# A change to a kernel

A Trainium2 kernel in Tile. Each change is traced through the code before it is run; then its result is given, and at the end why.

## The inputs

From the reference program:

~~~python
D_MODEL = 1024
BATCH = 1
SEQ = 256
DEPTH = 1
HEAD_DIM = 64
ROPE_THETA = 10000.0
RMS_EPS = 1e-6
Q_BLOCK = 128
A_HEADS = 8
A_KV_HEADS = 2
IDX_HEADS = 4
IDX_DIM = 64
TOPK_MAX = 256
B_PATTERNS = ((128, 1), (512, 4), (2048, 16))
B_N_GROUPS = 3
B_HEADS = 8
MEM_LEN = 256
M_HEADS = 4
M_HEAD_DIM = 128
BRANCH_WIDTH = 512
N_BRANCHES = 3
MOE_GROUPS = 4
EXPERTS_PER_GROUP = 4
N_EXPERTS = 16
MOE_TOPK = 2
EXPERT_HIDDEN = 512
IN_SPLITS = (512, 128, 128, 256, 64, 4, 1536, 1536, 1536, 512)
IN_WIDTH = 6212
DEPTH_2 = 2
CHUNK = 64
EPS = 1e-6
A_HEADS_2 = D_MODEL // 128
A_DK = 64
A_DV = 64
B_HEADS_2 = D_MODEL // 128
B_DH = 64
C_DH = 64
C_DV = 2 * C_DH
C_HEADS = D_MODEL // C_DV
N_GROUPS = 4
EXPERTS_PER_GROUP_2 = 8
TOP_K_IN_GROUP = 2
D_EXPERT = D_MODEL // 2
N_EVEN = (DEPTH_2 + 1) // 2
N_ODD = DEPTH_2 // 2
EVEN_IN = sum(_EVEN_COLS)
EVEN_SPLITS = tuple(int(c) for c in np.cumsum(_EVEN_COLS)[:-1])
EVEN_OUT = A_HEADS_2 * A_DV + B_HEADS_2 * B_DH
def setup_inputs(seed=0):
    out = dict(first_inputs(seed))
    for name, value in second_inputs(seed + 1).items():
        if name != "x":
            out[name + "_2"] = value
    return out
def setup_inputs(seed=0):
    import zlib
    import numpy as np
    out = dict(_drawn_inputs(seed))
    spreads = {}
    factors = {'g_mem': 7.676,
     'b_group': 4.673,
     'b_sub': 13.22,
     'hgrn_out_norm_2': 2.913,
     'fox_q_norm_2': 4.097,
     'fox_k_norm_2': 5.473,
     'diff_q_norm_2': 3.128,
     'diff_k_norm_2': 2.743,
     'diff_lambda_q1_2': 49.171,
     'diff_lambda_k1_2': 26.229,
     'diff_subln_2': 3.009,
     'diff_lambda_q2_2': 8.0,
     'diff_lambda_k2_2': 8.0,
     'g_ffn': 3.895}
    for name, (base, spread) in spreads.items():
        noise = np.random.default_rng([zlib.crc32(name.encode()), seed]).standard_normal(out[name].shape)
        drawn = base * np.exp(spread * noise) if base else spread * noise
        out[name] = jnp.asarray(drawn.astype(out[name].dtype))
    for name, factor in factors.items():
        out[name] = (out[name] * factor).astype(out[name].dtype)
    return out
~~~

## The kernel

This version passes the check below. Parts that the changes do not touch are left out, as marked.

~~~python
import math
from contextlib import ExitStack
import numpy as np
import concourse.bass as bass
import concourse.tile as tile
from concourse import mybir
from concourse._compat import with_exitstack
F32 = mybir.dt.float32
F32R = mybir.dt.float32r
I32 = mybir.dt.int32
U32 = mybir.dt.uint32
AF = mybir.ActivationFunctionType
OP = mybir.AluOpType
AX = mybir.AxisListType
PSUM = bass.MemoryType.PSUM
T = 256
D = 1024
EPS = 1e-6
NEG = -1.0e30
TAKEN = -3.0e38
PI = math.pi
STG = 2
CAP1 = 64
CAP2 = 32
LAMBDA_INIT = 0.8 - 0.6 * math.exp(-0.3 * 1)
def _constants():
# ... lines 27 to 34 left out
    cols["caus"] = caus
    chunk = np.zeros((128, 256))
    chunk[:, 128:] = np.where(p[None, :] // 64 <= p[:, None] // 64, 0.0, NEG)
    cols["chunk"] = chunk
    cols["iota1"] = np.broadcast_to(np.arange(1, 65)[None, :], (128, 64))
    cols["iotae"] = np.broadcast_to(np.arange(32)[None, :], (128, 32))
    half = 32
    inv = (10000.0 ** (-np.arange(half) / half)).astype(np.float32)
    pos = np.arange(T, dtype=np.float32)
    ang = (pos[:, None] * inv[None, :]).astype(np.float32)
    c, sn = np.cos(ang.astype(np.float64)), np.sin(ang.astype(np.float64))
    for t in range(2):
        cols["cos%d" % t] = c[t * 128:(t + 1) * 128]
        cols["sin%d" % t] = sn[t * 128:(t + 1) * 128]
        cols["nsin%d" % t] = -sn[t * 128:(t + 1) * 128]
    cols["inv"] = np.broadcast_to(inv[None, :], (128, half))
    cols["end"] = np.zeros((128, 0))
    back = (128 + p)[:, None] - k[None, :]
    m = []
    for w, d in ((128, 1), (512, 4), (2048, 16)):
        ok = (back >= 0) & (back <= w) & (back % d == 0)
        m.append(np.where(ok, 0.0, NEG))
    cols["dil"] = np.concatenate(m, axis=1)
    lev = []
    s, t = p[:, None], p[None, :]
    for m in (64, 32, 16, 8, 4, 2, 1):
        lev.append((s // (2 * m) == t // (2 * m)) & (s % (2 * m) < m) & (t % (2 * m) >= m))
    lev.append(s == t)
    cols["lev"] = np.concatenate([x.astype(np.float64) for x in lev], axis=1)
    off, parts, at = {}, [], 0
    for n, v in cols.items():
        v = np.asarray(v, dtype=np.float32)
        off[n] = (at, v.shape[1])
        parts.append(v)
        at += v.shape[1]
    return np.ascontiguousarray(np.concatenate(parts, axis=1)), off
CONST, COFF = _constants()
def shaped(x, shape, off=0):
    v = x[:shape[0], off:off + int(np.prod(shape[1:]))]
    if len(shape) == 3:
        v = v.rearrange("p (a b) -> p a b", a=shape[1])
    elif len(shape) == 4:
        v = v.rearrange("p (a b c) -> p a b c", a=shape[1], b=shape[2])
    return v
def flat(x):
    return x.rearrange("p a b -> p (a b)") if len(x.shape) == 3 else x
class Ring:
    def __init__(self, core, words, slots=1, dtype=F32, name="ring"):
        self.pieces, self.at = [], 0
        for _ in range(slots):
            x = core.t("w", [128, 4096], name=name, dtype=dtype)
            self.pieces += [x[:, o:o + words] for o in range(0, 4096 - words + 1, words)]
    def get(self, shape):
        x = self.pieces[self.at % len(self.pieces)]
        self.at += 1
        return shaped(x, shape)
def rows_bcast(ap, off, n, parts=128):
    return bass.AP(tensor=ap.tensor, offset=ap.offset + off, ap=[[0, parts], [1, n]])
class Core:
    def __init__(self, ctx, tc, a):
        self.tc, self.nc, self.a = tc, tc.nc, a
        pool = lambda n, **kw: ctx.enter_context(tc.tile_pool(name=n, bufs=1, **kw))
        self.sb = pool("sb")
        self.pp = pool("pp", space=PSUM)
        self.c = {}
        self.cst = a["cst"]
    SB = {"w": (4096, 10), "s2": (512, 7), "s1": (256, 7), "s0": (64, 20), "h": (2048, 1)}
    def t(self, tag, shape, name=None, dtype=F32):
        n = int(np.prod(shape[1:]))
        size, bufs = self.SB[tag]
        assert n <= size, (tag, shape)
        x = self.sb.tile([128, size], dtype, name=name or tag, tag=tag, bufs=bufs)
        return shaped(x, shape)
    PSB = {"mm": (512, 3), "tr": (512, 2), "at": (512, 2), "pv": (512, 1)}
    def ps(self, tag, shape, name=None):
        n = int(np.prod(shape[1:]))
        size, bufs = self.PSB[tag]
        assert n <= size, (tag, shape)
        x = self.pp.tile([128, size], F32, name=name or tag, tag=tag, bufs=bufs)
        return shaped(x, shape)
    def load_const(self, name, dst):
        o, w = COFF[name]
        self.nc.gpsimd.dma_start(dst, self.cst[:, o:o + w])
        self.c[name] = dst
    def wload(self, src, k=8):
        f = src.shape[-1]
        x = self.t("w", [128, k, f], name="w")
        self.nc.sync.dma_start(x, src.rearrange("(p k) f -> p k f", k=k))
        return x
    def rstd(self, ss, n, width=1):
        nc = self.nc
        r = self.t("s0", [128, width], name="rstd")
        nc.scalar.activation(r, ss, AF.Sqrt, bias=self.eps1, scale=1.0 / n)
        nc.vector.reciprocal(r, r)
        return r
    def stats(self, h):
        ss = self.t("s0", [128, 2], name="ss")
        for t in range(2):
            junk = self.work.get([128, D])
            self.nc.scalar.activation(junk, flat(h[t]), AF.Square, accum_out=ss[:, t:t + 1])
        return self.rstd(ss, float(D), 2)
    def tposed(self, src, dst, t, gain=None, engine=0):
        nc = self.nc
        n = src.shape[1]
        for k0 in range(0, n, 4):
            m = min(4, n - k0)
            p = self.ps("tr", [128, m, 128])
            for k in range(m):
                nc.tensor.transpose(p[:, k, :], src[:, k0 + k, :], self.c["ident"])
            d = dst[:, k0:k0 + m, t * 128:(t + 1) * 128]
            if gain is not None:
                nc.vector.tensor_tensor(d, p, gain[:, k0:k0 + m, None].to_broadcast([128, m, 128]), op=OP.mult)
            elif (k0 // 4 + engine) % 2:
                nc.vector.tensor_copy(d, p)
            else:
                nc.scalar.activation(d, p, AF.Copy)
    def split(self, hl, src, at):
        nc = self.nc
        hi, lo = at(hl[0]), at(hl[1])
        nc.scalar.activation(hi, src, AF.Copy)
        nc.vector.tensor_tensor(lo, src, hi.bitcast(F32), op=OP.subtract)
    def pair(self, n, x=None, off=0, name="pair"):
        if x is None:
            x = self.t("w", [128, 4096], name=name, dtype=F32R)
        return [shaped(x, [128, n, T], off), shaped(x, [128, n, T], off + n * T)]
    def tpair(self, src, hl, t, gain=None):
        nc = self.nc
        n = src.shape[1]
        for k0 in range(0, n, 4):
            m = min(4, n - k0)
            p = self.ps("tr", [128, m, 128])
            for k in range(m):
                nc.tensor.transpose(p[:, k, :], src[:, k0 + k, :], self.c["ident"])
            if gain is not None:
                x = self.t("s2", [128, m, 128], name="tg")
                nc.vector.tensor_tensor(x, p, gain[:, k0:k0 + m, None].to_broadcast([128, m, 128]), op=OP.mult)
                p = x
            self.split(hl, p, lambda d: d[:, k0:k0 + m, t * 128:(t + 1) * 128])
    def rows_pair(self, h, gain, name="nT"):
        hl = self.pair(8, name=name)
        for t in range(2):
            self.tpair(h[t], hl, t, gain=gain)
        return hl
    def parts(self, w, j, c0, n):
        hl = [self.stage.get([128, n]) for _ in range(2)]
        self.split(hl, w[:, j, c0:c0 + n], lambda d: d)
        return hl
    def proj(self, xhl, w, n, c0=0):
        k = w.shape[1]
        p = [self.ps("mm", [128, n]) for _ in range(2)]
        for j in range(k):
            wh, wl = self.parts(w, j, c0, n)
            for t in range(2):
                xh, xl = (x[:, j, t * 128:(t + 1) * 128] for x in xhl)
                nc = self.nc
                nc.tensor.matmul(p[t], xh, wh, start=(j == 0), stop=False)
                nc.tensor.matmul(p[t], xl, wh, start=False, stop=False)
                nc.tensor.matmul(p[t], xh, wl, start=False, stop=(j == k - 1))
        return p
    def proj_t(self, xhl, w):
        nc = self.nc
        p = [self.ps("mm", [128, 2, T]) for _ in range(2)]
        for j in range(8):
            wh, wl = self.parts(w, j, 0, 512)
            for c in range(4):
                o = p[c // 2][:, c % 2, :]
                ch, cl = wh[:, c * 128:(c + 1) * 128], wl[:, c * 128:(c + 1) * 128]
                nc.tensor.matmul(o, ch, xhl[0][:, j, :], start=(j == 0 and c % 2 == 0), stop=False, skip_group_check=True)
                nc.tensor.matmul(o, ch, xhl[1][:, j, :], start=False, stop=False, skip_group_check=True)
                nc.tensor.matmul(o, cl, xhl[0][:, j, :], start=False, stop=(j == 7), skip_group_check=True)
        return p
    def rope(self, src, nh, cos, sin, nsin, r=None):
        nc = self.nc
        s3 = src.rearrange("p (h d) -> p h d", d=32)
        s4 = src.rearrange("p (h two d) -> p h two d", two=2, d=32)
        a = self.t("s2", [128, nh * 64], name="ra")
        b = self.t("s2", [128, nh * 64], name="rb")
        b4 = b.rearrange("p (h two d) -> p h two d", two=2, d=32)
        def mul(out, x, w, m):
            w = w[:, None, :].to_broadcast([128, m, 32])
            if r is None:
                nc.vector.tensor_tensor(out, x, w, op=OP.mult)
            else:
                nc.vector.scalar_tensor_tensor(out, x, r, w, op0=OP.mult, op1=OP.mult)
        mul(a.rearrange("p (h d) -> p h d", d=32), s3, cos, 2 * nh)
        mul(b4[:, :, 0, :], s4[:, :, 1, :], nsin, nh)
        mul(b4[:, :, 1, :], s4[:, :, 0, :], sin, nh)
        nc.vector.tensor_tensor(a, a, b, op=OP.add)
        return a
    def transpose_p(self, P, nblk):
        nc = self.nc
# ... lines 226 to 236 left out
    def addmax(self, out, ps, mask, mx, first=TAKEN):
        self.nc.vector.tensor_tensor_reduce(out, ps, mask, 1.0, first, OP.add, OP.max, mx)
    def out_scaled(self, pv, r, dst, H, dh, k):
        m = dh // k
        self.nc.vector.tensor_tensor(
            dst.rearrange("t k (h m) -> t h m k", h=H),
            pv.rearrange("t h (m k) -> t h m k", k=k),
            r[:, :, None, None].to_broadcast([128, H, m, k]), op=OP.mult)
    def mixer1(self, h):
        nc, a = self.nc, self.a
        W = a["w_in"][0]
        self.stage = Ring(self, 512, STG, dtype=F32R, name="stage")
        self.work = Ring(self, 1024, name="work")
        nT = self.rows_pair(h, self.par["g_mix"])
        rs = self.stats(h)
# ... lines 252 to 256 left out
        slot = self.t("w", [128, 4096], name="qkv")
# ... lines 258 to 301 left out
        for dst, c0, src in ((mqT, None, nT), (kmT, 0, memT)):
# ... lines 303 to 309 left out
        for t in range(2):
# ... lines 311 to 316 left out
            for g in range(2):
                ps = self.pair_logits(aqT, akT, t, nk, lambda c: 2 * g + c, lambda c: g)
                P = self.work.get([128, 4, nk])
# ... lines 320 to 327 left out
                PT = self.transpose_p(P.rearrange("p a b -> p (a b)"), 4 * (t + 1))
# ... lines 329 to 340 left out
        for t in range(2):
            y = self.ps("pv", [128, 4, 128], name="pv")
            sm = self.t("s0", [128, 4], name="sm")
            P = self.work.get([128, 4, 256])
            for g in range(2):
                ps = self.ps("at", [128, 2, 256])
# ... lines 347 to 352 left out
                for c in range(2):
                    hh = 2 * g + c
                    nc.scalar.activation(P[:, hh, :], ps[:, c, :], AF.Exp, bias=nm[:, c:c + 1], scale=rq[:, t:t + 1],
                                         accum_out=sm[:, hh:hh + 1])
            PT = self.transpose_p(P.rearrange("p a b -> p (a b)"), 8)
# ... lines 358 to 365 left out
        bkT = self.t("w", [128, 12, T], name="bkT")
        for base, dst in ((1092, bqT), (2628, bkT), (4164, None)):
            for g in range(3):
                p = self.proj(nT, self.wload(W[:, base + g * 512:base + (g + 1) * 512]), 512)
                for t in range(2):
                    if dst is None:
                        nc.scalar.activation(bv[:, t, g * 512:(g + 1) * 512], p[t], AF.Copy, scale=rs[:, t:t + 1])
                    else:
                        self.tposed(blk(self.rope(p[t], 8, *cs(t), rs[:, t:t + 1])), dst[:, 4 * g:4 * g + 4], t)
        for t in range(2):
            nk = 128 * (t + 1)
            mask = dil if t else shaped(dil, [128, 3, 256])[:, :, 128:256]
            sm = self.t("s0", [128, 8], name="sm")
            y = self.ps("pv", [128, 8, 64], name="pv")
            for hh in range(8):
                i = hh % 2
                P = self.work.get([128, 3 * nk])
                mx = self.t("s0", [128, 1], name="mx1")
                for n, gs in enumerate(((0, 1), (2,)) if t else ((0, 1, 2),)):
                    ps = self.ps("at", [128, len(gs) * nk])
                    for x, g in enumerate(gs):
                        nc.tensor.matmul(ps[:, x * nk:(x + 1) * nk],
                                         bqT[i * 64:(i + 1) * 64, 4 * g + hh // 2, t * 128:(t + 1) * 128],
                                         bkT[i * 64:(i + 1) * 64, 4 * g + hh // 2, 0:nk], start=True, stop=True)
                    if t:
                        cols = slice(gs[0] * nk, (gs[-1] + 1) * nk)
                        self.addmax(P[:, cols], ps, mask[:, cols], mx, mx if n else TAKEN)
                    else:
                        g3 = lambda x: x.rearrange("p (g k) -> p g k", g=3)
                        self.addmax(g3(P), g3(ps), mask, mx)
                nc.vector.tensor_scalar(mx, mx, -0.125, None, op0=OP.mult)
                nc.scalar.activation(P, P, AF.Exp, bias=mx, scale=0.125, accum_out=sm[:, hh:hh + 1])
                PT = self.transpose_p(P, 3 * (t + 1))
                for g in range(3):
# ... lines 400 to 410 left out
        for i in (0, 2, 1):
            for nb in range(2):
                c0 = i * D + nb * 512
                bg = self.t("s2", [128, 512], name="bg")
                nc.gpsimd.dma_start(bg, rows_bcast(a["b_gate"], c0, 512))
                p = self.proj(nT, self.wload(a["w_gate"][0][:, c0:c0 + 512]), 512)
                for t in range(2):
                    gt = gate[:, t, nb * 512:(nb + 1) * 512]
                    nc.vector.scalar_tensor_tensor(gt, p[t], rs[:, t:t + 1], bg, op0=OP.mult, op1=OP.add)
                    nc.scalar.activation(gt, gt, AF.Tanh, scale=0.5)
                    nc.vector.tensor_scalar(gt, gt, 0.5, 0.5, op0=OP.mult, op1=OP.add)
            wb = self.wload(a["w_branch"][0, i], k=4)
            if i == 0:
                pr = self.t("w", [128, 4096], name="yhl", dtype=F32R)
            hl = self.pair(4, pr, 2048 * (i % 2))
            self.split(hl, yT[i], lambda d: d)
            for nb in range(2):
                p = self.proj(hl, wb, 512, c0=nb * 512)
                for t in range(2):
                    m = merged[:, t, :, nb * 64:(nb + 1) * 64]
                    p3 = p[t].rearrange("t (p k) -> t k p", k=8)
                    g3 = gate[:, t, nb * 512:(nb + 1) * 512].rearrange("t (p k) -> t k p", k=8)
                    if i == 0:
                        nc.vector.tensor_tensor(m, p3, g3, op=OP.mult)
                    else:
                        x = self.t("s2", [128, 8, 64], name="gx")
                        nc.vector.tensor_tensor(x, p3, g3, op=OP.mult)
                        nc.gpsimd.tensor_tensor(m, m, x, op=OP.add)
        mT = self.pair(8, name="mT")
        for t in range(2):
            self.tpair(merged[:, t], mT, t)
        self.out_proj(mT, a["w_out"][0], h)
    def pair_logits(self, qT, kT, t, nk, qc, kc):
        ps = [self.ps("at", [128, 2, nk]) for _ in range(2)]
        for c in range(2):
            for i in range(2):
                self.nc.tensor.matmul(ps[i][:, c, :], qT[i * 64:(i + 1) * 64, qc(c), t * 128:(t + 1) * 128],
                                      kT[i * 64:(i + 1) * 64, kc(c), 0:nk], start=True, stop=True)
        return ps
    def out_proj(self, xhl, w_ap, h):
        for nb in range(2):
            p = self.proj(xhl, self.wload(w_ap[:, nb * 512:(nb + 1) * 512]), 512)
            for t in range(2):
                s = h[t][:, :, nb * 64:(nb + 1) * 64]
                self.nc.vector.tensor_tensor(s, p[t].rearrange("t (p k) -> t k p", k=8), s, op=OP.add)
    def select_keys(self, iqT, ikT, iw, t, nk, caus):
        nc = self.nc
        ps = self.pair_logits(iqT, ikT, t, nk, lambda c: c, lambda c: 0)
        rl = self.work.get([128, 4, nk])
        for i in range(2):
            nc.scalar.activation(rl[:, 2 * i:2 * i + 2, :], ps[i], AF.Relu, scale=0.0625)
        sc = self.t("s1", [128, nk], name="score")
        order = (0, 2, 1, 3)
        for n, slot in enumerate(order):
            s = rl[:, slot, :]
            wcol = iw[:, t, n:n + 1]
            nc.vector.scalar_tensor_tensor(sc, s, wcol, caus if n == 0 else sc, op0=OP.mult, op1=OP.add)
        for r in range(8):
            v8 = self.t("s0", [128, 8], name="v8")
# ... lines 470 to 473 left out
        nc.vector.tensor_tensor(sel, sel, caus, op=OP.add)
        return sel
    def mixer2(self, h):
        nc, a = self.nc, self.a
        W = a["even_w_in_2"][0]
        self.stage = Ring(self, 512, STG, dtype=F32R, name="stage")
        self.work = Ring(self, 1024, name="work")
        nT = self.rows_pair(h, self.par["g_fm"])
        r1 = self.stats(h)
        gb = self.work.get([128, D])
        nc.gpsimd.dma_start(gb, rows_bcast(a["g_final"], 0, D))
        for t in range(2):
            nc.vector.scalar_tensor_tensor(h[t], h[t], r1[:, t:t + 1], gb.rearrange("t (p k) -> t k p", k=8),
                                           op0=OP.mult, op1=OP.mult)
        rs = self.stats(h)
        nc.vector.tensor_tensor(rs, rs, r1, op=OP.mult)
        lb, om = self.par["lb"], self.par["lbo"]
        rT = self.t("s1", [128, T], name="rT")
        pr = self.ps("tr", [128, T])
        for t in range(2):
            dg = self.t("s1", [128, 128], name="dg")
            nc.vector.tensor_scalar(dg, self.c["ident"], rs[:, t:t + 1], None, op0=OP.mult)
            nc.tensor.matmul(pr[:, t * 128:(t + 1) * 128], self.c["ones"], dg, start=True, stop=True)
        nc.vector.tensor_copy(rT, pr)
        big = self.t("w", [128, 4, 4, T], name="hg")
        cum, kk, qq, fl = big[:, 0], big[:, 1], big[:, 2], big[:, 3]
        p = self.proj_t(nT, self.wload(W[:, 512:1024]))
        rb = rT[:, None, :].to_broadcast([128, 2, T])
        for i in range(2):
            nc.vector.tensor_tensor(fl[:, 2 * i:2 * i + 2, :], p[i], rb, op=OP.mult)
        nc.scalar.activation(fl, fl, AF.Sigmoid)
        for c in range(4):
            nc.vector.tensor_scalar(fl[:, c, :], fl[:, c, :], om[:, c:c + 1], lb[:, c:c + 1], op0=OP.mult, op1=OP.add)
        nc.vector.tensor_scalar(kk, fl, -1.0, 1.0, op0=OP.mult, op1=OP.add)
        nc.scalar.activation(fl, fl, AF.Ln)
        p = self.proj_t(nT, self.wload(W[:, 0:512]))
        for i in range(2):
            nc.vector.tensor_tensor(qq[:, 2 * i:2 * i + 2, :], p[i], rb, op=OP.mult)
        nc.scalar.activation(qq, qq, AF.Silu)
        for c in range(4):
            nc.vector.tensor_tensor_scan(cum[:, c, :], fl[:, c, :], fl[:, c, :], 0.0, op0=OP.add, op1=OP.bypass)
        slot = self.t("w", [128, 4096], name="ST")
        ST = shaped(slot, [128, 8, 3, 128])
        self.load_const("lev", slot[:, 3072:4096])
        lev = shaped(slot, [128, 8, 128], 3072).bitcast(I32)
        for n, m in enumerate((128, 64, 32, 16, 8, 4, 2, 1, 0)):
            if m:
                nb = T // (2 * m)
                A = self.work.get([128, 4, T])
                v = lambda x: x.rearrange("p c (b two m) -> p (c b) two m", two=2, m=m)
                lo, up = slice(0, 1), slice(1, 2)
                mid = v(cum)[:, :, 0, m - 1:m].to_broadcast([128, 4 * nb, m])
                nc.vector.tensor_tensor(v(A)[:, :, 0, :], mid, v(cum)[:, :, 0, :], op=OP.subtract)
                nc.vector.tensor_tensor(v(A)[:, :, 1, :], v(cum)[:, :, 1, :], mid, op=OP.subtract)
                nc.scalar.activation(A, A, AF.Exp)
                nc.vector.tensor_tensor(v(A)[:, :, 0, :], v(A)[:, :, 0, :], v(kk)[:, :, 0, :], op=OP.mult)
                nc.vector.tensor_tensor(v(A)[:, :, 1, :], v(A)[:, :, 1, :], v(qq)[:, :, 1, :], op=OP.mult)
                L, R = A, A
            else:
                L, R = kk, qq
            blocks = ((0, 1, 2),) if m == 128 else ((0, 0, 0), (1, 1, 1))
            for g in range(2):
                for s, t, b in blocks:
                    ps = [self.ps("at", [128, 2, 128]) for _ in range(2)]
                    for c in range(2):
                        for i in range(2):
                            nc.tensor.matmul(ps[i][:, c, :],
                                             L[i * 64:(i + 1) * 64, 2 * g + c, s * 128:(s + 1) * 128],
                                             R[i * 64:(i + 1) * 64, 2 * g + c, t * 128:(t + 1) * 128],
                                             start=True, stop=True)
                    for i in range(2):
                        src = ps[i]
                        dst = ST[:, 4 * g + i:4 * g + 4:2, b, :]
                        if m == 128:
                            nc.vector.tensor_copy(dst, src)
                        elif m == 64:
                            nc.vector.tensor_tensor(dst, src, self.c["lev"][:, 0:128][:, None, :].to_broadcast([128, 2, 128]), op=OP.mult)
                        else:
                            nc.vector.copy_predicated(dst, lev[:, n - 1:n, :].to_broadcast([128, 2, 128]), src)
        slot = self.t("w", [128, 4096], name="oc")
        oc = shaped(slot, [128, 2, 8, 128])
        ai = shaped(slot, [128, 2, 512], 2048)
        sgs = shaped(slot, [128, 2, 512], 3072)
        on = self.par["hgrn_out_norm_2"]
        p = self.proj(nT, self.wload(W[:, 1024:1536]), 512)
        for t in range(2):
            nc.scalar.activation(ai[:, t, :], p[t], AF.Copy, scale=rs[:, t:t + 1])
        p = self.proj(nT, self.wload(W[:, 1536:2048]), 512)
        for t in range(2):
            nc.scalar.activation(sgs[:, t, :], p[t], AF.Silu, scale=rs[:, t:t + 1])
        for t in range(2):
            sg = sgs[:, t, :]
            y = self.ps("pv", [128, 8, 64], name="pv")
            for hh in range(8):
                for s in range(t + 1):
                    b = 2 if s != t else t
                    nc.tensor.matmul(y[:, hh, :], ST[:, hh, b, :], ai[:, s, hh * 64:(hh + 1) * 64],
                                     start=(s == 0), stop=(s == t))
            o = self.t("s2", [128, 8, 64], name="ho")
            r = self.head_rstd(y, 8, 64)
            nc.vector.tensor_tensor(o, y, r[:, :, None].to_broadcast([128, 8, 64]), op=OP.mult)
            nc.vector.tensor_tensor(o, o, on[:, None, :].to_broadcast([128, 8, 64]), op=OP.mult)
            nc.vector.tensor_tensor(oc[:, t, :, 0:64].rearrange("t k (h m) -> t h m k", h=8),
                                    o.rearrange("t h (m k) -> t h m k", k=8),
                                    sg.rearrange("t (h m k) -> t h m k", h=8, k=8), op=OP.mult)
        w_bf = self.wload(W[:, 3584:3592])
        fb = self.par["fb"][0:8, :]
        p = self.proj(nT, w_bf, 8)
        fr = self.t("s0", [128, 2, 8], name="fr")
        pt = self.ps("tr", [8, T])
        for t in range(2):
            nc.vector.tensor_scalar(fr[:, t, :], p[t], rs[:, t:t + 1], None, op0=OP.mult)
            nc.tensor.transpose(pt[:, t * 128:(t + 1) * 128], fr[:, t, :], self.c["ident"])
        p = pt
        z = self.t("s1", [8, T], name="z")
        e = self.t("s1", [8, T], name="e")
        fcum = self.t("s1", [8, T], name="fcum")
        nc.vector.tensor_scalar(z, p, fb, None, op0=OP.add)
        nc.vector.tensor_scalar(e, z, -1.0, None, op0=OP.mult)
        nc.vector.tensor_tensor(e, e, z, op=OP.min)
        nc.scalar.activation(e, e, AF.Exp)
        nc.scalar.activation(e, e, AF.Ln, bias=1.0)
        nc.vector.tensor_scalar(z, z, 0.0, None, op0=OP.min)
        nc.vector.tensor_tensor(z, z, e, op=OP.subtract)
        nc.vector.tensor_tensor_scan(fcum, z, z, 0.0, op0=OP.add, op1=OP.bypass)
        ncum = self.t("s1", [8, T], name="ncum")
        nc.vector.tensor_scalar(ncum, fcum, -1.0, None, op0=OP.mult)
        ct = self.t("s0", [128, 2, 8], name="ct")
        for t in range(2):
            p = self.ps("tr", [128, 8])
            nc.tensor.transpose(p, fcum[:, t * 128:(t + 1) * 128], self.c["ident"][0:8, 0:8])
            nc.vector.tensor_copy(ct[:, t, :], p)
        slot = self.t("w", [128, 4096], name="fox")
        qT = shaped(slot, [128, 4, T])
        kT = shaped(slot, [128, 4, T], 1024)
        vv = shaped(slot, [128, 2, 512], 2048)
        gq, gk = self.par["fox_q_norm_2"], self.par["fox_k_norm_2"]
        for c0, dst, gn in ((2048, qT, gq), (2560, kT, gk), (3072, None, None)):
            p = self.proj(nT, self.wload(W[:, c0:c0 + 512]), 512)
            for t in range(2):
                if dst is None:
                    nc.scalar.activation(vv[:, t, :], p[t], AF.Copy, scale=rs[:, t:t + 1])
                else:
                    x = self.head_norm(p[t], 8, gn, rs[:, t:t + 1])
                    self.tposed(x.rearrange("p (a b) -> p a b", b=128), dst, t)
        for t in range(2):
            nk = 128 * (t + 1)
            caus = self.c["caus"][:, 256 - nk:]
            sm = self.t("s0", [128, 8], name="sm")
            y = self.ps("pv", [128, 8, 64], name="pv")
            for g in range(2):
                ps = [self.ps("at", [128, 2, nk]) for _ in range(2)]
                for c in range(2):
                    for i in range(2):
                        hh = 4 * g + 2 * c + i
                        o = ps[i][:, c, :]
                        nc.tensor.matmul(o, qT[i * 64:(i + 1) * 64, 2 * g + c, t * 128:(t + 1) * 128],
                                         kT[i * 64:(i + 1) * 64, 2 * g + c, 0:nk], start=True, stop=False)
                        nc.tensor.matmul(o, self.c["ident"][0:8, hh:hh + 1].to_broadcast([8, 128]), ncum[:, 0:nk],
                                         start=False, stop=True)
                lg = P = self.work.get([128, 4, nk])
                for c in range(2):
                    for i in range(2):
                        hh = 2 * c + i
                        nc.vector.scalar_tensor_tensor(lg[:, hh, :], ps[i][:, c, :],
                                                       ct[:, t, 4 * g + hh:4 * g + hh + 1], caus,
                                                       op0=OP.add, op1=OP.add)
                nm = self.t("s0", [128, 4], name="nm")
                nc.vector.tensor_reduce(nm, lg, axis=AX.X, op=OP.max, negate=True)
                for hh in range(4):
                    nc.scalar.activation(P[:, hh, :], lg[:, hh, :], AF.Exp, bias=nm[:, hh:hh + 1], scale=1.0,
                                         accum_out=sm[:, 4 * g + hh:4 * g + hh + 1])
                PT = self.transpose_p(P.rearrange("p a b -> p (a b)"), 4 * (t + 1))
                for hh in range(4):
                    for kt in range(t + 1):
                        nc.tensor.matmul(y[:, 4 * g + hh, :], PT[:, hh * (t + 1) + kt, :],
                                         vv[:, kt, (4 * g + hh) * 64:(4 * g + hh + 1) * 64],
                                         start=(kt == 0), stop=(kt == t))
            nc.vector.reciprocal(sm, sm)
            self.out_scaled(y, sm, oc[:, t, :, 64:128], 8, 64, 8)
        oT = self.pair(8, name="oT")
        for t in range(2):
            self.tpair(oc[:, t], oT, t)
        self.out_proj(oT, a["even_w_out_2"][0], h)
    def head_rstd(self, src, H, dh, r=None):
        nc = self.nc
        sq = self.work.get([128, H, dh])
        ss = self.t("s0", [128, H], name="hss")
        nc.scalar.activation(sq, src, AF.Square, scale=1.0 if r is None else r)
        nc.vector.tensor_reduce(ss, sq, axis=AX.X, op=OP.add)
        q = self.rstd(ss, float(dh), H)
        if r is not None:
            nc.vector.tensor_scalar(q, q, r, None, op0=OP.mult)
        return q
    def head_rstd_wide(self, src, H, dh):
        nc = self.nc
        sq = self.work.get([128, H, dh])
        ss = self.t("s0", [128, H], name="hss")
        r = self.t("s0", [128, H], name="rstd")
        nc.vector.tensor_scalar(sq, src, 2.0 ** -32, 2.0 ** 32, op0=OP.mult, op1=OP.min)
        nc.vector.tensor_scalar(sq, sq, -2.0 ** 32, None, op0=OP.max)
        nc.scalar.activation(sq, sq, AF.Square)
        nc.vector.tensor_reduce(ss, sq, axis=AX.X, op=OP.add)
        nc.scalar.activation(r, ss, AF.Sqrt, bias=self.epsb, scale=1.0 / dh)
        nc.vector.reciprocal(r, r)
        nc.vector.tensor_scalar(ss, ss, 2.0 ** 64, 2.0 ** -32, op0=OP.is_lt, op1=OP.mult)
        nc.vector.tensor_tensor(r, r, ss, op=OP.mult)
        return r
    def head_norm(self, p, H, gain, r):
        nc = self.nc
        p3 = p.rearrange("p (h d) -> p h d", h=H)
        q = self.head_rstd(p3, H, 64, r)
        x = self.t("s2", [128, H, 64], name="hn")
        nc.vector.tensor_tensor(x, p3, q[:, :, None].to_broadcast([128, H, 64]), op=OP.mult)
        nc.vector.tensor_tensor(x, x, gain[:, None, :].to_broadcast([128, H, 64]), op=OP.mult)
        return x.rearrange("p h d -> p (h d)")
    def turn_tables(self, pos, out):
        nc = self.nc
# ... lines 692 to 715 left out
    def lam(self, l, out):
        nc = self.nc
        s = self.t("s0", [128, 4], name="lams")
        j = self.t("s0", [128, 64], name="lamj")
        for i in range(2):
            nc.vector.scalar_tensor_tensor(j, l[:, 2 * i, :], 1.0, l[:, 2 * i + 1, :], op0=OP.mult, op1=OP.mult,
                                           accum_out=s[:, i:i + 1])
        nc.scalar.activation(s[:, 0:2], s[:, 0:2], AF.Exp)
        nc.vector.tensor_tensor(s[:, 2:3], s[:, 0:1], s[:, 1:2], op=OP.subtract)
        nc.vector.tensor_scalar(out, s[:, 2:3], LAMBDA_INIT, None, op0=OP.add)
    def lower_bound(self, l, lb, om):
        nc = self.nc
        e = self.t("s0", [128, 2, 4], name="lbe")
        m = self.t("s0", [128, 4], name="lbm")
        nc.vector.tensor_tensor(m, l[:, 0, :], l[:, 1, :], op=OP.max)
        for i in range(2):
            nc.vector.tensor_tensor(e[:, i, :], l[:, i, :], m, op=OP.subtract)
        nc.scalar.activation(e, e, AF.Exp)
        nc.vector.tensor_tensor(m, e[:, 0, :], e[:, 1, :], op=OP.add)
        nc.vector.reciprocal(m, m)
        nc.vector.tensor_tensor(lb, e[:, 0, :], m, op=OP.mult)
        nc.vector.tensor_scalar(om, lb, -1.0, 1.0, op0=OP.mult, op1=OP.add)
    def load_params(self):
        nc, a = self.nc, self.a
        self.par = {}
        x = self.sb.tile([128, 1024], F32, name="par", tag="par", bufs=1)
        at = 0
        def take(name, n):
            nonlocal at
            self.par[name] = x[:, at:at + n]
            at += n
            return self.par[name]
        q = nc.gpsimd
        gains = [("g_mix", a["g_mix"][0]), ("g_mem", a["g_mem"][0]), ("g_e1", a["g_ffn"][0]), ("g_fin", a["g_final"])]
        for l in range(2):
# ... lines 751 to 753 left out
        self.R = {}
        raw = self.t("w", [128, 4096], name="rraw")
        for i, (n, wg, we, ne) in enumerate((("e1", a["w_group"][0], a["w_sub"][0], 4),
                                             ("e2", a["moe_router_group_2"][0], a["moe_router_expert_2"][0], 8),
                                             ("e3", a["moe_router_group_2"][1], a["moe_router_expert_2"][1], 8))):
            E = 4 * ne
# ... lines 760 to 763 left out
            R = self.sb.tile([128, 8, 4 + E], F32, name="R" + n, tag="R" + n, bufs=1)
            nc.gpsimd.tensor_copy(R[:, :, 0:4], rg)
            for g in range(4):
                nc.gpsimd.tensor_copy(R[:, :, 4 + g * ne:4 + (g + 1) * ne], re[:, g])
            self.R[n] = R
        b = take("bias", 20)
# ... lines 770 to 777 left out
        lm = raw[:, 2048:2304].rearrange("p (a b) -> p a b", a=4)
        for i, n in enumerate(("q1", "k1", "q2", "k2")):
            q.dma_start(lm[:, i, :], rows_bcast(a["diff_lambda_%s_2" % n], 0, 64))
        pos = self.sb.tile([128, 2], I32, name="pos", tag="pos", bufs=1)
# ... lines 782 to 789 left out
    def derive_params(self):
        nc = self.nc
        l, lm, pos = self.derive
        P = self.par
        nc.vector.tensor_tensor(P["g_fm"], P["g_fin"], P["g_m2"], op=OP.mult)
        nc.vector.tensor_scalar(P["fox_q_norm_2"], P["fox_q_norm_2"], 0.125, None, op0=OP.mult)
        nc.vector.tensor_scalar(P["diff_subln_2"], P["diff_subln_2"], 1.0 - LAMBDA_INIT, None, op0=OP.mult)
        self.lam(lm, P["lam"])
        self.lower_bound(l, P["lb"], P["lbo"])
        self.turn_tables(pos, self.tabs)
    def mixer3(self, h):
        nc, a = self.nc, self.a
        W = a["odd_w_in_2"][0]
        self.stage = Ring(self, 512, STG, dtype=F32R, name="stage")
        self.work = Ring(self, 1024, name="work")
        nT = self.rows_pair(h, self.par["g_m3"])
        rs = self.stats(h)
        lam = self.par["lam"]
        gq, gk = self.par["diff_q_norm_2"], self.par["diff_k_norm_2"]
        qk = self.t("w", [128, 2, 8, T], name="qk")
        slot = self.t("w", [128, 4096], name="dv")
        vv = shaped(slot, [128, 2, 1024])
        oc = shaped(slot, [128, 2, 8, 128], 2048)
        for x in range(3):
            for nb in range(2):
                p = self.proj(nT, self.wload(W[:, x * 1024 + nb * 512:x * 1024 + (nb + 1) * 512]), 512)
                for t in range(2):
                    if x == 2:
                        nc.scalar.activation(vv[:, t, nb * 512:(nb + 1) * 512], p[t], AF.Copy, scale=rs[:, t:t + 1])
                    else:
                        y = self.head_norm(p[t], 8, gk if x else gq, rs[:, t:t + 1])
# ... lines 821 to 823 left out
        for t in range(2):
# ... lines 825 to 827 left out
            for g in range(2):
                y = self.ps("pv", [128, 4, 128], name="pv")
                for hp in range(2):
                    ps = [self.ps("at", [128, 2, nk]) for _ in range(2)]
# ... lines 832 to 858 left out
                    PT = self.transpose_p(Pd.rearrange("p a b -> p (a b)"), 2 * (t + 1))
# ... lines 860 to 874 left out
    def router(self, h, gain, rs, R, bias, ne):
        nc = self.nc
        E = 4 * ne
        slot = self.t("w", [128, 4096], name="xT")
# ... lines 879 to 926 left out
        ps = self.ps("mm", [128, E], name="cnt")
# ... lines 928 to 930 left out
        nc.vector.tensor_reduce(most, ps, axis=AX.X, op=OP.max)
# ... lines 932 to 947 left out
    def moe(self, h, name, bias, w1, w3, w2, ne, cap):
        nc = self.nc
        E = 4 * ne
        self.work = Ring(self, 1024, name="work")
        gain = self.par["g_" + name]
        rs = self.stats(h)
# ... lines 954 to 966 left out
    def experts(self, src, first, mid, last, gain, rs, comb, posm, w1, w3, w2, E, cap, weights=None):
# ... lines 968 to 970 left out
        for e0 in range(0, E, n):
            up = [self.eload(w, e0, n, 8) for w in (w1, w3)]
            G = self.t("s1", [128, 2, n, cap], name="G")
# ... lines 974 to 1000 left out
            GC = self.t("s1", [128, 2, n, cap], name="GC")
            for t in range(2):
                nc.vector.tensor_tensor(GC[:, t], G[:, t], comb[:, t, e0:e0 + n, None].to_broadcast([128, n, cap]), op=OP.mult)
            GT = self.t("s1", [128, 2, 128], name="GT")
# ... lines 1005 to 1019 left out
            py = [self.ps("at", [128, 512], name="py") for _ in range(2)]
# ... lines 1021 to 1037 left out
    def eload(self, w, e0, n, k):
        f = w.shape[-1]
        m = k // n
        v = w[e0:e0 + n].rearrange("e (p k) f -> p e k f", k=k)
        slots = []
        for q in range(n):
            x = self.t("w", [128, n, m, f], name="w")
            self.nc.sync.dma_start(x, v[:, :, q * m:(q + 1) * m, :])
            slots.append(x)
        return lambda i, j: slots[j // m][:, i, j % m, :]
# ... lines 1048 to 1050 left out
        hh = self.t("h", [128, 2, 8, 128], name="h")
# ... lines 1052 to 1076 left out
    def setup(self):
        nc = self.nc
        self.eps1 = self.sb.tile([128, 1], F32, name="eps1", tag="eps1", bufs=1)
        self.epsb = self.sb.tile([128, 1], F32, name="epsb", tag="epsb", bufs=1)
        self.over = self.sb.tile([128, 1], F32, name="over", tag="over", bufs=1)
# ... lines 1082 to 1085 left out
        x = self.sb.tile([128, n], F32, name="consts", tag="consts", bufs=1)
# ... lines 1087 to 1104 left out
_INS = ['x', 'mem', 'g_mix', 'g_mem', 'w_in', 'w_mem_kv', 'w_gate', 'b_gate', 'w_branch', 'w_out', 'g_ffn', 'w_group',
# ... lines 1106 to 1110 left out
def kernel(**inputs):
# ... lines 1112 to 1115 left out
    for name in _INS + ["cst"]:
        v = np.ascontiguousarray(CONST if name == "cst" else inputs[name])
        arrays["in_%s_dram" % name] = v
        args[name] = nc.dram_tensor("in_%s_dram" % name, v.shape, mybir.dt.from_np(v.dtype), kind="ExternalInput").ap()
    out = nc.dram_tensor("out_0_dram", (1, T, D), F32, kind="ExternalOutput").ap()
# ... lines 1121 to 1125 left out
~~~

## The check

Each version is built for the chip and then run in the instruction-level simulator with its race detector on. The run must end, and the outputs must be finite and agree with the reference within bounds. A version can fail by a data race, a semaphore race, a deadlock, NaN or inf, wrong values, a read of memory that it has not written, or a refusal by the build. The simulator fills memory that was never written with NaN and refuses most reads of bytes that still belong to an earlier tile. Tile gives a tile its slot at its first write; tiles of one tag take their slots in the order in which the code first writes them, while other ready work may be reordered; a deadlock over slots is found when the kernel is built.

## Change 1, to the kernel above

~~~diff
--- before.py
+++ after.py
@@ -56,8 +56,8 @@
         m.append(np.where(ok, 0.0, NEG))
     cols["dil"] = np.concatenate(m, axis=1)
     lev = []
-    s, t = p[:, None], p[None, :]
-    for m in (64, 32, 16, 8, 4, 2, 1):
+    s, t = p[:, None] % 64, p[None, :64]
+    for m in (32, 16, 8, 4, 2, 1):
         lev.append((s // (2 * m) == t // (2 * m)) & (s % (2 * m) < m) & (t % (2 * m) >= m))
     lev.append(s == t)
     cols["lev"] = np.concatenate([x.astype(np.float64) for x in lev], axis=1)
@@ -513,15 +513,15 @@
         for c in range(4):
             nc.vector.tensor_tensor_scan(cum[:, c, :], fl[:, c, :], fl[:, c, :], 0.0, op0=OP.add, op1=OP.bypass)
         slot = self.t("w", [128, 4096], name="ST")
-        ST = shaped(slot, [128, 8, 3, 128])
-        self.load_const("lev", slot[:, 3072:4096])
-        lev = shaped(slot, [128, 8, 128], 3072).bitcast(I32)
-        for n, m in enumerate((128, 64, 32, 16, 8, 4, 2, 1, 0)):
+        S1, S2, S3 = shaped(slot, [128, 8, 2, 64]), shaped(slot, [128, 8, 2, 64], 1024), shaped(slot, [128, 8, 128], 2048)
+        self.load_const("lev", slot[:, 3072:3520])
+        lev = shaped(slot, [128, 7, 64], 3072)
+        levi = lev.bitcast(I32)
+        def level(n, m):
             if m:
                 nb = T // (2 * m)
                 A = self.work.get([128, 4, T])
                 v = lambda x: x.rearrange("p c (b two m) -> p (c b) two m", two=2, m=m)
-                lo, up = slice(0, 1), slice(1, 2)
                 mid = v(cum)[:, :, 0, m - 1:m].to_broadcast([128, 4 * nb, m])
                 nc.vector.tensor_tensor(v(A)[:, :, 0, :], mid, v(cum)[:, :, 0, :], op=OP.subtract)
                 nc.vector.tensor_tensor(v(A)[:, :, 1, :], v(cum)[:, :, 1, :], mid, op=OP.subtract)
@@ -531,44 +531,60 @@
                 L, R = A, A
             else:
                 L, R = kk, qq
-            blocks = ((0, 1, 2),) if m == 128 else ((0, 0, 0), (1, 1, 1))
-            for g in range(2):
-                for s, t, b in blocks:
+            if m == 128:
+                for g in range(2):
                     ps = [self.ps("at", [128, 2, 128]) for _ in range(2)]
                     for c in range(2):
                         for i in range(2):
-                            nc.tensor.matmul(ps[i][:, c, :],
-                                             L[i * 64:(i + 1) * 64, 2 * g + c, s * 128:(s + 1) * 128],
-                                             R[i * 64:(i + 1) * 64, 2 * g + c, t * 128:(t + 1) * 128],
+                            r = slice(i * 64, (i + 1) * 64)
+                            nc.tensor.matmul(ps[i][:, c, :], L[r, 2 * g + c, 0:128], R[r, 2 * g + c, 128:256], start=True, stop=True)
+                    for i in range(2):
+                        nc.scalar.activation(S3[:, 4 * g + i:4 * g + 4:2, :], ps[i], AF.Copy)
+                return
+            ps = [self.ps("at", [128, 4, 2, 64]) for _ in range(2)]
+            for i in range(2):
+                r = slice(i * 64, (i + 1) * 64)
+                for c in range(4):
+                    for b in range(2):
+                        if m == 64:
+                            nc.tensor.matmul(ps[i][0:64, c, b, :], L[r, c, b * 128:b * 128 + 64],
+                                             R[r, c, b * 128 + 64:b * 128 + 128], start=True, stop=True)
+                            continue
+                        for u in range(2):
+                            o = b * 128 + u * 64
+                            nc.tensor.matmul(ps[i][u * 64:(u + 1) * 64, c, b, :], L[r, c, o:o + 64], R[r, c, o:o + 64],
                                              start=True, stop=True)
-                    for i in range(2):
-                        src = ps[i]
-                        dst = ST[:, 4 * g + i:4 * g + 4:2, b, :]
-                        if m == 128:
-                            nc.vector.tensor_copy(dst, src)
-                        elif m == 64:
-                            nc.vector.tensor_tensor(dst, src, self.c["lev"][:, 0:128][:, None, :].to_broadcast([128, 2, 128]), op=OP.mult)
-                        else:
-                            nc.vector.copy_predicated(dst, lev[:, n - 1:n, :].to_broadcast([128, 2, 128]), src)
+            for i in range(2):
+                if m == 64:
+                    nc.scalar.activation(S2[0:64, i:8:2], ps[i][0:64], AF.Copy)
+                elif m == 32:
+                    nc.vector.tensor_tensor(S1[:, i:8:2], ps[i], lev[:, 0:1, None, :].to_broadcast([128, 4, 2, 64]), op=OP.mult)
+                else:
+                    nc.vector.copy_predicated(S1[:, i:8:2], levi[:, n - 2:n - 1, None, :].to_broadcast([128, 4, 2, 64]), ps[i])
         slot = self.t("w", [128, 4096], name="oc")
         oc = shaped(slot, [128, 2, 8, 128])
         ai = shaped(slot, [128, 2, 512], 2048)
         sgs = shaped(slot, [128, 2, 512], 3072)
         on = self.par["hgrn_out_norm_2"]
-        p = self.proj(nT, self.wload(W[:, 1024:1536]), 512)
-        for t in range(2):
-            nc.scalar.activation(ai[:, t, :], p[t], AF.Copy, scale=rs[:, t:t + 1])
-        p = self.proj(nT, self.wload(W[:, 1536:2048]), 512)
-        for t in range(2):
-            nc.scalar.activation(sgs[:, t, :], p[t], AF.Silu, scale=rs[:, t:t + 1])
-        for t in range(2):
+        def value():
+            p = self.proj(nT, self.wload(W[:, 1024:1536]), 512)
+            for t in range(2):
+                nc.scalar.activation(ai[:, t, :], p[t], AF.Copy, scale=rs[:, t:t + 1])
+        def outgate():
+            p = self.proj(nT, self.wload(W[:, 1536:2048]), 512)
+            for t in range(2):
+                nc.scalar.activation(sgs[:, t, :], p[t], AF.Silu, scale=rs[:, t:t + 1])
+        def hgrn_out(t):
             sg = sgs[:, t, :]
             y = self.ps("pv", [128, 8, 64], name="pv")
             for hh in range(8):
-                for s in range(t + 1):
-                    b = 2 if s != t else t
-                    nc.tensor.matmul(y[:, hh, :], ST[:, hh, b, :], ai[:, s, hh * 64:(hh + 1) * 64],
-                                     start=(s == 0), stop=(s == t))
+                v = ai[:, :, hh * 64:(hh + 1) * 64]
+                lo, up = slice(0, 64), slice(64, 128)
+                if t:
+                    nc.tensor.matmul(y[:, hh, :], S3[:, hh, :], v[:, 0, :], start=True, stop=False, skip_group_check=True)
+                nc.tensor.matmul(y[lo, hh, :], S1[lo, hh, t, :], v[lo, t, :], start=not t, stop=True, skip_group_check=True)
+                nc.tensor.matmul(y[up, hh, :], S1[up, hh, t, :], v[up, t, :], start=not t, stop=False, skip_group_check=True)
+                nc.tensor.matmul(y[up, hh, :], S2[lo, hh, t, :], v[lo, t, :], start=False, stop=True, skip_group_check=True)
             o = self.t("s2", [128, 8, 64], name="ho")
             r = self.head_rstd(y, 8, 64)
             nc.vector.tensor_tensor(o, y, r[:, :, None].to_broadcast([128, 8, 64]), op=OP.mult)
@@ -608,7 +624,7 @@
         kT = shaped(slot, [128, 4, T], 1024)
         vv = shaped(slot, [128, 2, 512], 2048)
         gq, gk = self.par["fox_q_norm_2"], self.par["fox_k_norm_2"]
-        for c0, dst, gn in ((2048, qT, gq), (2560, kT, gk), (3072, None, None)):
+        def fox_proj(c0, dst, gn):
             p = self.proj(nT, self.wload(W[:, c0:c0 + 512]), 512)
             for t in range(2):
                 if dst is None:
@@ -616,7 +632,7 @@
                 else:
                     x = self.head_norm(p[t], 8, gn, rs[:, t:t + 1])
                     self.tposed(x.rearrange("p (a b) -> p a b", b=128), dst, t)
-        for t in range(2):
+        def fox_att(t):
             nk = 128 * (t + 1)
             caus = self.c["caus"][:, 256 - nk:]
             sm = self.t("s0", [128, 8], name="sm")
@@ -651,6 +667,24 @@
                                          start=(kt == 0), stop=(kt == t))
             nc.vector.reciprocal(sm, sm)
             self.out_scaled(y, sm, oc[:, t, :, 64:128], 8, 64, 8)
+        levels = list(enumerate((128, 64, 32, 16, 8, 4, 2, 1, 0)))
+        level(*levels[0])
+        fox_proj(2048, qT, gq)
+        level(*levels[1])
+        level(*levels[2])
+        fox_proj(2560, kT, gk)
+        level(*levels[3])
+        level(*levels[4])
+        fox_proj(3072, None, None)
+        level(*levels[5])
+        level(*levels[6])
+        value()
+        level(*levels[7])
+        level(*levels[8])
+        outgate()
+        for t in range(2):
+            hgrn_out(t)
+            fox_att(t)
         oT = self.pair(8, name="oT")
         for t in range(2):
             self.tpair(oc[:, t], oT, t)
~~~

### Trace

1. The hunks, in order.
- `_constants`: `lev` becomes 7 masks of 64 columns (m = 32..1, then the diagonal), rows taken mod 64; 448 columns.
- `ST` slot ("w"): `S1` words 0..1023, `S2` 1024..2047, `S3` 2048..3071, `lev` 3072..3519; the level loop becomes `level(n, m)`.
- `level`: m = 128 keeps [128, 2, 128] "at" tiles; the others use two "at" tiles [128, 4, 2, 64] with 64-partition outputs; evacuation to `S3`, `S2`, `S1`.
- `value`, `outgate`, `hgrn_out` become functions; `hgrn_out` writes the "pv" tile `y` with matmuls on partition halves.
- `fox_proj`, `fox_att` become functions.
- A new call order: levels between projections, then `hgrn_out(t)`, `fox_att(t)`.

2. Constants. `p[:, None] % 64` against `p[None, :64]` gives [128, 64] per mask, 7 × 64 = 448 columns, and `slot[:, 3072:3520]` is 448 wide. Index: m = 32 is n = 2 and reads `lev[:, 0:1]`; m = 16 is n = 3, `levi[:, 1:2]`, mask 16; m = 0 is n = 8, index 6, the diagonal. All in range. How `setup` uses the offsets is left out; `lev` is the last column group, so earlier offsets do not move.

3. Closures. `slot` is rebound to "oc" and "fox" before the calls, but `level` uses only the views `S1`, `S2`, `S3`, `lev`, `levi`, formed earlier. `L, R`, `r`, `o`, `p` are locals. `fox_proj` and `value` read `W`, `nT`, `rs`, which are not rebound. No name points at the wrong buffer.

4. Level matmuls. Each `ps[i]` is 4 × 2 × 64 = 512 fp32, one bank. Operands `L[r, ...]` start at partition 0 for i = 0 and 64 for i = 1, and each i has its own tile, so the two row tiles write different banks. The halves u = 0, 1 write partitions 0..63 and 64..127 of one bank: column tiles, which the Trainium skill, page "PSUM — Partial Sum Buffer", says may share a bank at the same time. Every matmul is `start=True, stop=True`; a later start clears bits, not data. For m = 64 only partitions 0..63 are written, and `ps[i][0:64]` is all that is read.

5. Head order and first writes. `ps[i][:, c]` is head 2c + i, and `S1[:, i:8:2]` lists heads i, i+2, i+4, i+6: they match. `S1` is written in full at m = 32 by the `tensor_tensor` multiply, and the `copy_predicated` levels follow on VectorE. `S2` is written on partitions 0..63 and read only as `S2[lo, ...]`. `S3` is written for g = 0, 1 and i = 0, 1, all eight heads. No read of unwritten bytes.

6. Values. Within a 128-token block b: pairs in one 64-half come from `S1` (partition u·64 + s, column t), pairs from the lower half to the upper from `S2`, block 0 to block 1 from `S3`. In A the lower half of each 2m block carries k, the upper carries q, and the exponents are differences of `cum` that are at most 0, so the masked-out products are finite and the multiply by 0 gives 0. The sums equal those of the old `ST`.

7. "w" slots, `bufs` 10. Live during the levels: `stage` (2), `work` (1), `nT`, `big`, the `ST` slot, "fox" from `fox_proj(2048)`, "oc" from `value()`: 8. That leaves 2 for `wload`, each released after its `proj`. `oT` comes after `big` and `ST` are done. Tiles of "w" still held from `build` are left out. `w_bf` is written and read before the levels. No cycle shows.

8. Small tags and rings. `rs` holds one "s0" slot of 20, `ct` another; `ncum` holds one "s1" slot of 7. `work` has four pieces: A is taken, used by the matmuls and dropped inside one `level`, and `head_rstd` takes the next piece, so no piece is reused while live. "pv" has one slot: `hgrn_out(0)`, `fox_att(0)`, `hgrn_out(1)`, `fox_att(1)` each finish reading `y` without needing the next `y`.

9. `hgrn_out(0)`, accumulation bits, head hh. `y[lo]` with `start=True` clears quadrants 0, 1 and writes columns hh·64..hh·64+63. `y[up]` with `start=True` clears quadrants 2, 3 and writes. The `S2` matmul, `start=False`, finds those bits set and adds. For t = 1 the `S3` matmul starts on all 128 partitions, and the three that follow add. Head hh+1 starts only after head hh is complete. In issue order the sums are right.

10. `hgrn_out`, row tiles. Do writes from different row tiles meet in one bank? `y` is 8 × 64 = 512 fp32, one bank. The operand start partitions give the tile position:
- `y[lo] ← S1[lo], v[lo]`: row 0, column 0, quadrants 0, 1.
- `y[up] ← S1[up], v[up]`: row 64, column 64, quadrants 2, 3.
- `y[up] ← S2[lo], v[lo]`: row 0, column 64, quadrants 2, 3.
The second and third are neighbours on TensorE, use disjoint row groups, and write the same bank, quadrants and columns.

11. Is anything between them? The Trainium skill, page "TensorE: Matmul & The Clock Gate", states that matmuls start and end in program order, but that matmuls in different row groups run concurrently, starting about 4 ns apart. Order of start and end therefore does not keep the two writes apart. The PSUM page states that different row tiles may not access one bank at the same time, that software has to synchronise them, and that two such writes of one tiling mode into one bank and quadrant raise the collision error at 4 or more columns; these write 64. Tile gives two TensorE instructions on one tile queue order only, with no semaphore. `skip_group_check=True` adds no wait. The passing code issued these matmuls with 128-row operands, and `pair_logits` gives each row tile its own `ps[i]`; the new lines put both in `y`. The first and second matmul are also different row tiles in that bank, on different quadrants. The suspicion stands, first at t = 0, hh = 0, and again for all 16 head trips.

12. Operand legality. ScalarE copies PSUM to SBUF in fp32. The `tensor_tensor` and `copy_predicated` each take one PSUM input, with the mask in SBUF from partition 0; the broadcast mask has 3 free dims. Start partitions are 0 or 64. Both SBUF operands of each matmul share a start partition.

13. Weighing. Indices, first writes, slots and accumulation bits close in steps 2 to 9, and no refusal follows from the printed lines. One fault remains: `y[up, hh, :]` is written by the row-64 tile (`S1[up]`) and at once by the row-0 tile (`S2[lo]`) in the single "pv" bank with nothing holding them apart. It is present on every schedule. The forecast is a PSUM bank conflict in `hgrn_out(0)`, reported as a data race.

Verdict before the run: it fails with a data race (chance of passing: 22 in 100).

### Result

The version failed with a data race.

~~~text
PsumBankConflict: PSUM bank conflict (core 0): PE WRITE(pv_5474) and the earlier PE WRITE(pv_5474) both use PSUM bank 7, partitions 64-95, and nothing orders them: the earlier instruction is PE instruction #3151 and engine PE is only synchronized with PE instructions through #3133. PSUM collision: two Tensor Engine matmuls from different row tiles (stationary operands at SBUF partitions 64 and 0, tiling mode 64x64) write the same PSUM bank quadrant (partitions 64-127 and 64-127) without ordering. The PE array runs different row tiles of one tiling mode concurrently; on trn2 this is NRT error 1004 (PSUM_COLLISION) at 4 or more fp32 columns per matmul and silently wrong sums at 1-2 columns.
Prior Instruction I-5476 :  PE Matmult out=[dt.float32@pv_5474_set+32768:[[512, 64], [1, 64]]] in=[dt.float32@oc_4640_set+264192:[[4096, 64], [1, 64]], dt.float32@ST_4638_set+262144:[[4096, 64], [1, 64]]] start_tensor_calc=True stop_tensor_calc=False tile_size=(64, 64) tile_position=(64, 64) 
Current Instruction I-5477 :  PE Matmult out=[dt.float32@pv_5474_set+32768:[[512, 64], [1, 64]]] in=[dt.float32@oc_4640_set+2048:[[4096, 64], [1, 64]], dt.float32@ST_4638_set+1024:[[4096, 64], [1, 64]]] start_tensor_calc=False stop_tensor_calc=True tile_size=(64, 64) tile_position=(0, 64) 
~~~

## Trying a fix

Step 10 found it: I-5476, `S1[up]` at row 64, and I-5477, `S2[lo]` at row 0, write bank 7, partitions 64-127 of pv_5474. The repair needs one row tile for `y[up]`: copying `S1`'s upper half into `S2`'s free half permits one 128-row matmul.

~~~diff
--- before.py
+++ after.py
@@ -584,6 +584,5 @@
                     nc.tensor.matmul(y[:, hh, :], S3[:, hh, :], v[:, 0, :], start=True, stop=False, skip_group_check=True)
                 nc.tensor.matmul(y[lo, hh, :], S1[lo, hh, t, :], v[lo, t, :], start=not t, stop=True, skip_group_check=True)
-                nc.tensor.matmul(y[up, hh, :], S1[up, hh, t, :], v[up, t, :], start=not t, stop=False, skip_group_check=True)
-                nc.tensor.matmul(y[up, hh, :], S2[lo, hh, t, :], v[lo, t, :], start=False, stop=True, skip_group_check=True)
+                nc.tensor.matmul(y[up, hh, :], S2[:, hh, t, :], v[:, t, :], start=not t, stop=True, skip_group_check=True)
             o = self.t("s2", [128, 8, 64], name="ho")
             r = self.head_rstd(y, 8, 64)
@@ -682,4 +681,5 @@
         level(*levels[7])
         level(*levels[8])
+        nc.vector.tensor_copy(S2[64:128], S1[64:128])
         outgate()
         for t in range(2):
~~~

The 128-row contraction adds the `S2` and `S1` parts for the upper queries in one write, so no row-64 tile touches `y`. The copy follows the last `S1` level and fills partitions the m = 64 level leaves free; no new slot is needed. The remaining risk is the mix of 64-row and 128-row tiles in one bank, accumulating after `S3` at t = 1, and faults later in the run that the stop hid. A pass is likely. Chance of passing: 88 in 100.

The patched version passed the check.

By the diff no row-64 tile writes `y` any more, and the pass confirms that no conflict is reported and that the sums hold, in the simulator only: the patched version was not run on a chip. The patch cures the fault. It gives up the two 64-row matmuls for the upper queries and adds a VectorE copy. "The repair needs one row tile" is too strong: a wait between the two writes, or separate banks, would also keep them apart.

## Why change 1 failed

The rule comes from the Trainium skill, page "PSUM — Partial Sum Buffer": TensorE writes from different row tiles of one tiling mode into one bank and quadrant collide when nothing orders them, with error 1004 from 4 columns. These share tiling mode 64x64 and write 64 columns, so by that rule a chip would report error 1004 (not run).

The kernel before the change filled the same `y` with 128-row operands, so it had no separate row tiles there.

The trace in hindsight. Steps 10 and 11 decided it: the tile positions taken from the start partitions, the pair and the first trip (t = 0, hh = 0) match I-5476 and I-5477.

Step 11 also flagged the `y[lo]` and `y[up]` pair on different quadrants. The checker did not report it, its effect on a chip is not run, and the patched version no longer has that pair of row tiles.

Step 2 rested on left-out `setup` lines. Step 7 rested on left-out `build` lines, and the successful build settles that slot doubt. The patched version keeps the level arithmetic of step 6, and its pass supports it. The separate `S2` addition in step 9 is gone from that version, so the pass does not test it.

To carry over. When a change splits a 128-row matmul into pieces of fewer rows, list for each piece the start partition and row count of its operands and the PSUM bank and partitions it writes. Pieces from different row tiles of one tiling mode that write one bank and quadrant collide unless a wait or an explicit drain keeps them apart, because TensorE queue order does not separate them.
